# A change to a kernel

A Trainium2 kernel in raw Bass. Each change is traced through the code before it is run; then its result is given, and at the end why.

## The inputs

From the reference program:

~~~python
D_MODEL = 1024
BATCH = 1
SEQ = 512
DEPTH = 1
N_HEADS = 8
N_KV_HEADS = 2
HEAD_DIM = 64
GQA_GROUP = N_HEADS // N_KV_HEADS
ATTN_DIM = N_HEADS * HEAD_DIM
KV_DIM = N_KV_HEADS * HEAD_DIM
WINDOW = 128
ATTN_BLOCK = 128
ROT_DIM = HEAD_DIM // 4
ROPE_THETA = 500000.0
CONV_DIM = D_MODEL // 2
CONV_WIDTH = 3
SPLIT_SIZES = (ATTN_DIM, KV_DIM, KV_DIM, CONV_DIM, CONV_DIM, CONV_DIM, D_MODEL, D_MODEL)
PROJ_WIDTH = sum(SPLIT_SIZES)
SPLIT_POINTS = tuple(int(v) for v in np.cumsum(SPLIT_SIZES)[:-1])
N_GROUPS = 4
EXPERTS_PER_GROUP = 8
N_EXPERTS = N_GROUPS * EXPERTS_PER_GROUP
TOP_K = 2
D_FF_EXPERT = D_MODEL // 4
MOE_BLOCK = 128
NORM_EPS = 1e-6
MASK_VALUE = -1e30
DEPTH_2 = 2
GRID_W = 64
Q_BLOCK = 128
ROPE_THETA_2 = 10000.0
EPS = 1e-6
A_HEADS = 8
A_KV_HEADS = 2
B_HEADS = 8
B_Q_RANK = 384
B_KV_RANK = 256
B_NOPE = 64
B_ROPE = 32
B_V = 64
C_HEADS = 16
C_WIN_ROWS = 8
C_WIN_COLS = 16
D_FF = 4 * D_MODEL
A_Q = A_HEADS * HEAD_DIM
A_KV = A_KV_HEADS * HEAD_DIM
def setup_inputs(seed=0):
    out = dict(first_inputs(seed))
    for name, value in second_inputs(seed + 1).items():
        if name != "x":
            out[name + "_2"] = value
    return out
def setup_inputs(seed=0):
    import zlib
    import numpy as np
    out = dict(_drawn_inputs(seed))
    spreads = {}
    factors = {'q_norm_g': 7.567,
     'k_norm_g': 8.0,
     'attn_sink': 8.0,
     'b_router_group': 7.907,
     'b_router_expert': 5.142,
     'norm_mix_2': 4.155,
     'ev_a_q_norm_2': 8.0,
     'ev_a_k_norm_2': 8.0,
     'ev_b_q_norm_2': 8.0,
     'ev_b_kv_norm_2': 8.0,
     'od_rpb_2': 7.115}
    for name, (base, spread) in spreads.items():
        noise = np.random.default_rng([zlib.crc32(name.encode()), seed]).standard_normal(out[name].shape)
        drawn = base * np.exp(spread * noise) if base else spread * noise
        out[name] = __import__('jax').numpy.asarray(drawn.astype(out[name].dtype))
    for name, factor in factors.items():
        out[name] = (out[name] * factor).astype(out[name].dtype)
    return out
~~~

## The kernel

This version passes the check below. Parts that the changes do not touch are left out, as marked.

~~~python
from contextlib import ExitStack
import numpy as np
import concourse.bass as bass
from concourse import mybir
F = mybir.dt.float32
R = mybir.dt.float32r
I32 = mybir.dt.int32
U32 = mybir.dt.uint32
ALU = mybir.AluOpType
ACT = mybir.ActivationFunctionType
AX = mybir.AxisListType.X
T = 512
# ... lines 13 to 30 left out
def after(e, sem, n):
    if n > 0:
        e.wait_ge(sem, n)
# ... lines 34 to 53 left out
def program(nc, A):
    ctx = ExitStack()
    with ctx:
        def sem(name):
            return ctx.enter_context(nc.semaphore(name))
        def at(name, shape, dt, kb):
            return nc.alloc_sbuf_tensor_at(name, shape, dt, offset=BASE + int(kb * KB))
        banks = ctx.enter_context(nc.psum_tensor("bank", [128, 8, 512], F))
        bank = [banks[:, i, :] for i in range(8)]
# ... lines 63 to 65 left out
        whi = [at(f"whi{i}", [128, 1024], R, k) for i, k in enumerate((104, 112, 116))]
        wlo = [at(f"wlo{i}", [128, 1024], R, k) for i, k in enumerate((108, 120, 124))]
        ident = at("ident", [128, 128], F, 128)
# ... lines 69 to 77 left out
        bro = at("bro", [128, 36], F, 133.25)
        wr = at("wr", [128, 8, 36], F, 133.5)
        nsink = at("nsink", [128, 8], F, 134.625)
        GO = at("GO", [128, 4, 32], F, 134.75)
        fl = at("fl", [128, 1], F, 135.25)
        fli = at("fli", [1, 1], I32, 135.375)
        tok = at("tok", [128, 8, 2], F, 135.5)
        rbc = at("rbc", [128, T], F, 136)
        acc = at("acc", [128, T], F, 138)
        tm = [at(f"tm{i}", [128, T], F, 140 + 2 * i) for i in range(2)]
        rc, fcol, gslot, tslot = keep[:, 0:4], keep[:, 16:20], keep[:, 24:40], keep[:, 40:42]
        consts = ((ident, "c_ident"), (ones, "c_ones"), (bones, "c_bones"), (permB, "c_permB"), (triu, "c_triu"),
                  (io64, "c_io64"), (tok, "c_tok"), (bro, "b_router"), (wr, "w_router"))
        qF = at("qF", [128, 4, T], F, 144)
        kF = at("kF", [128, T], F, 152)
        vF = at("vF", [128, 4, 128], F, 154)
# ... lines 94 to 100 stand in the diff
        PTF = [[at("PTF0", [128, 5, 256], F, 174), at("PTF1", [128, 5, 256], F, 187.5)],
               [at("PTF2", [128, 5, 256], F, 192.5), at("PTF3", [128, 5, 256], F, 197.5)]]
        PbF = [at(f"PbF{i}", [128, 384], F, k) for i, k in enumerate((138, 139.5, 141, 142.5, 156, 157.5))]
        M1 = at("M1", [128, 2, 8, T], R, 144)
        gm = [at(f"gm{i}", [128, T], F, 176 + 2 * i) for i in range(8)]
        XG = at("XG", [128, 8, T], F, 176)
        g2 = vec[:, VEC_G2:VEC_G2 + 8]
        GU = [at(f"GU{i}", [128, 8, 512], F, k) for i, k in enumerate((64, 144, 16, 32, 80, 176, 112))]
        DN = [at(f"DN{i}", [128, 2, 1024], F, k) for i, k in enumerate((48, 56, 96, 104, 192, 168))]
        lgs = at("lgs", [36, T], F, 200)
        rows = [at(f"rows{b}", [128, D], F, 160 + 4 * b) for b in range(4)]
        onehot = at("onehot", [128, 8, CAP], F, 200)
        M = at("M", [128, 8, 3, NE], F, 136)
        hb = [at(f"hb{i}", [128, D], F, k) for i, k in enumerate((140, 164))]
        hT = at("hT", [128, 8, 128], F, 160)
        yb = [at(f"yb{i}", [128, D], F, k) for i, k in enumerate((136, 200))]
        hid = at("hid", [128, 256], F, 133.5)
        hidT = at("hidT", [128, 2, 128], F, 204)
        YG = [[at(f"YG{k}{b}", [128, D], F, n + 4 * b) for b in range(4)] for k, n in enumerate((144, 64))]
        place = at("place", [128, T], F, 205)
        pick = [at(f"pick{q}", [128, T], R, 192 + 2 * q) for q in range(2)]
        yhi, ylo = ([at(f"y{n}{q}", [128, D], R, k) for q, k in enumerate(ks)]
                    for n, ks in (("hi", (168, 164)), ("lo", (172, 160))))
# ... lines 124 to 134 left out
            return t
        L = small("L", 4, 36)
        best = {n: [small(n + c, 4, 1 if c in "mi" else w) for c in ("m", "d", "x", "i", "o")]
                for n, w in (("g", 4), ("u", 8), ("v", 8))}
        gd, gs, pg = small("gd", 4, 4), small("gs", 4, 1), small("pg", 4, 1)
        ei4, ein, e2, osum = small("ei4", 4, 4, 8), small("ein", 4, 8), small("e2", 4, 8), small("osum", 4, 8)
        dd, ex = small("dd", 4, 1), small("ex", 4, 1)
        AK, AS = small("AK", 2, 4, 32), small("AS", 4, 32)
        tmp, rr, ok = small("tmp", 2, 4, 32), small("rr", 2, 4), small("ok", 2, 4)
        dn, gt, gk, gov = small("dn", 4, 1), small("gt", 2, 4), small("gk", 2, 4), small("gov", 2, 4)
        flag = small("flag", 8)
        ropeA = at("ropeA", [128, 2, T], F, 156)
        ropeB = [at("ropeB0", [128, T], F, 160), at("ropeB1", [128, T], F, 204)]
        turnQ = [at(f"turnQ{i}", [128, T], F, 156 + 2 * i) for i in range(2)]
        qA = at("qA", [128, 4, T], F, 144)
        kA = at("kA", [128, T], F, 152)
# ... lines 151 to 157 stand in the diff
        PTA = [[at("PTA0", [128, 4, T], F, 162), at("PTA1", [128, 4, T], F, 170)],
               [at("PTA2", [128, 4, T], F, 26), at("PTA3", [128, 4, T], F, 34)]]
        PbA = [at(f"PbA{i}", [128, T], F, k) for i, k in enumerate((56, 58, 60, 62, 72, 138))]
        qB = [at(f"qB{i}", [128, T], F, k) for i, k in enumerate((16, 18, 20, 22, 24, 42, 44, 46))]
        kB = at("kB", [128, 8, T], F, 162)
        vB = at("vB", [128, 4, T], F, 144)
        PTB = [[at("PTB0", [128, 4, T], F, 26), at("PTB1", [128, 4, T], F, 34)],
               [at("PTB2", [128, 4, T], F, 188), at("PTB3", [128, 4, T], F, 196)]]
        PbB = [at(f"PbB{i}", [128, T], F, k) for i, k in enumerate((178, 180, 182, 184, 186, 204, 152, 154))]
        U = at("U", [128, 2, 8, T], R, 144)
        fu = [at(f"fu{i}", [128, T], F, 176 + 2 * i) for i in range(4)]
        qC = at("qC", [128, 8, T], F, 144)
        kC = at("kC", [128, 8, T], F, 160)
        vC = at("vC", [128, 4, D], F, 176)
        rb8 = at("rb8", [128, T], F, 196)
        bia = [at(f"bia{i}", [128, 896], F, 192 + 3.5 * i) for i in range(2)]
        PTC = [[at("PTC0", [128, 4, T], F, 48), at("PTC1", [128, 4, T], F, 56)],
               [at("PTC2", [128, 4, T], F, 64), at("PTC3", [128, 4, T], F, 72)]]
        PbC = [at(f"PbC{i}", [128, 384], F, k) for i, k in enumerate((199.25, 200.75, 202.25, 203.75, 205.25, 138, 139.5, 141))]
# ... lines 177 to 184 left out
        for n, (name, w) in enumerate(VECS):
# ... lines 186 to 224 left out
        s_hi, s_lo, s_tile, s_free = sem("split_hi"), sem("split_lo"), sem("tile_done"), sem("bank_freed")
        s_hhi, s_hlo, s_wr = sem("scaled_hi"), sem("scaled_lo"), sem("router_scaled")
        s_sq, s_acc, s_ssq, s_rexp, s_rbc = sem("squared"), sem("squares_added"), sem("square_sum"), sem("root_first"), sem("root")
        s_zsq, s_bones, s_hrt, s_hrt2, s_qn = sem("head_squared"), sem("head_sum"), sem("head_root"), sem("head_root2"), sem("head_normed")
        s_perm, s_cos, s_sin, s_rope = sem("turned"), sem("by_cos"), sem("by_sin"), sem("rotated")
        s_part = [sem(f"s_partners{i}") for i in range(2)]
        s_vt, s_vnat = sem("v_turned"), sem("v_natural")
# ... lines 232 to 257 left out
        def product(e, c, n, tiles):
            e.wait_ge(s_lo, c + 1)
            count = len(tiles)
            for k, (hi, lo) in enumerate(tiles):
# ... lines 262 to 284 left out
        def turn_four(e, out, src, idn, w=128):
            for b in range(4):
                last = e.transpose(out[:, b * w:(b + 1) * w], src(b), idn)
            return last
        def head_sum(e, i, g, s):
            e.wait_ge(s_zsq, g + 1)
            after(e, s_qn, g - 1)
            e.matmul(bank[4 + i % 2][:, :], bones[:, :], s[:, :], start=True, stop=True).then_inc(s_bones, 1)
        def heads_tensor(e, h, q, k, v, v_ready, ready, PT, Pb):
# ... lines 294 to 309 left out
            for t in range(h.end):
# ... lines 311 to 321 left out
                if u >= 0:
                    pi, b = h.step(u)
                    lo, hi = h.kbs[b]
                    for hd in range(2):
# ... lines 326 to 329 left out
                        for j in range(hi - lo):
                            last = e.transpose(out[:, j * 128:(j + 1) * 128], pb[:, j * 128:(j + 1) * 128], ident[:, :])
                        last.then_inc(s_tr, 1)
                    if pi:
                        values(pi - 1, (b,))
            yield h.end
            values(h.pairs - 1, range(4))
        def n_tiles(Hn):
            return [(Hn[:, 0, i, :], Hn[:, 1, i, :]) for i in range(8)]
        def tensor_front(e):
            n1 = n_tiles(H[0])
            products(e, (0,), (0,), n1, 0, 4, s_hlo, 0)
            products(e, (1,), (1,), n1, 0, 4, s_hlo, 0)
            products(e, (0, 1), (0, 1), n1, 4, 8, s_hlo, 0)
            product(e, 2, 2, n1)
            e.wait_ge(s_const, 144)
            square_sum(e, 0)
# ... lines 347 to 359 stand in the diff
                    e.wait_ge(s_free, 9)
            for t in heads_tensor(
                    e, hF, lambda pi, hd, b: qF[64 * hd:64 * hd + 64, pi, b * 128:(b + 1) * 128],
                    lambda pi, hd, lo, hi: kF[64 * hd:64 * hd + 64, lo * 128:hi * 128],
                    lambda pi, kb, hd: vF[:, kb, 64 * hd:64 * hd + 64], lambda pi: e.wait_ge(s_vnat, 1), ready, PTF, PbF):
                if t < hF.end:
                    c = 10 + t // 2
                    if t % 2 == 0:
                        e.wait_ge(s_free, c - 2 if c >= 12 else 8)
                    slices(e, c, conv_bank(c), n1, 4 * (t % 2), 4 * (t % 2) + 4)
                else:
                    e.wait_ge(s_mx, 32)
                    product(e, GATE + 1, 0, n1)
            at_tiles = [(attn_hi(k), attn_lo(k)) for k in range(4)]
            cv_tiles = [(conv_hi(k), conv_lo(k)) for k in range(4)]
            for i in range(8):
                for j, tiles in enumerate((n1, n1, cv_tiles, at_tiles)):
# ... lines 377 to 386 left out
                    after(e, s_free, max(c - 7, GATE + 1) if c > GATE + 6 else 0)
# ... lines 388 to 407 left out
            turn_four(e, bank[6], lambda b: lgs[:, b * 128:(b + 1) * 128], ident[0:36, 0:36], 36).then_inc(s_lg, 1)
            e.wait_ge(s_free, OUT1 + 8)
            for n in range(8):
                b, hf = n // 2, n % 2
                after(e, s_rows, n - 3)
                for k in range(4):
                    last = e.transpose(bank[n % 4][:, k * 128:(k + 1) * 128], X[:, 4 * hf + k, b * 128:(b + 1) * 128],
                                       ident[:, :])
# ... lines 416 to 434 left out
        def turn_rows_tensor(e, p):
            e.wait_ge(s_hb[p % 2], 16 * (p // 2 + 1))
            for hf in range(2):
# ... lines 438 to 441 left out
                for k in range(4):
                    i = 4 * hf + k
                    last = e.transpose(bank[hf][:, k * 128:(k + 1) * 128], hb[p % 2][:, i * 128:(i + 1) * 128], ident[:, :])
                last.then_inc(s_ht, 1)
        def tensor_experts(e, p0, p1):
            if p0 == 0:
                turn_rows_tensor(e, 0)
            for p in range(p0, p1):
# ... lines 450 to 453 left out
                after(e, s_hid, p - 1)
# ... lines 455 to 464 left out
                after(e, s_hidT, p)
                e.transpose(bank[4][:, 0:128], hid[:, 0:128], ident[:, :])
                e.transpose(bank[4][:, 128:256], hid[:, 128:256], ident[:, :]).then_inc(s_hidt, 1)
# ... lines 468 to 470 left out
                for h2 in range(2):
                    after(e, s_yv if h2 else s_ya, p)
# ... lines 473 to 477 left out
        def tensor_combine(e):
            for b, hf in ((0, 0), (1, 0), (0, 1), (1, 1), (2, 0), (2, 1), (3, 0), (3, 1)):
# ... lines 480 to 487 left out
                for i in range(4 * hf, 4 * hf + 4):
                    e.matmul(bank[i][:, b * 128:(b + 1) * 128], YG[0][b][:, i * 128:(i + 1) * 128], ident[:, :],
# ... lines 490 to 499 left out
        def tensor_rest(e):
# ... lines 501 to 506 left out
            for n in range(8):
                after(e, r_xg, n - 3)
                for k in range(4):
                    i = 4 * (n % 2) + k
                    last = e.transpose(ups[n % 4][:, k * 128:(k + 1) * 128], orow[n // 2][:, i * 128:(i + 1) * 128], ident[:, :])
                last.then_inc(r_xt, 1)
            e.wait_ge(r_xg, 8)
            for x in range(NE):
                s = x % 2
                e.wait_ge(r_dg, x + 1)
                after(e, r_hid, 2 * x)
                e.matmul(gate[:, :], ones[:, :], odg[:, :], start=True, stop=True).then_inc(r_gate, 1)
                e.wait_ge(r_w[s], 32 * (x // 2 + 1))
                for m in range(2):
                    for j in range(2):
                        after(e, r_took, 4 * (x - 1) + 2 * m + j + 1)
                        for k in range(8):
                            last = e.matmul(ups[2 * m + j][:, :], oGU[s][:, k, (2 * j + m) * 128:(2 * j + m + 1) * 128],
                                            XG[:, k, :], start=k == 0, stop=k == 7)
                        last.then_inc(r_mm, 1)
                e.wait_ge(r_hid, 2 * x + 2)
                for i in range(8):
                    n = (8 * x + i) % 3
                    after(e, r_add, 8 * x + i - 2)
                    for k in range(2):
                        last = e.matmul(outs[n][:, :], oDN[:, k, i * 128:(i + 1) * 128], oa[k][:, :],
                                        start=k == 0, stop=k == 1)
                    last.then_inc(r_down, 1)
            e.wait_ge(r_add, 8 * NE)
        def tensor_back(e):
            n3 = n_tiles(H[0])
            e.wait_ge(s_comb, 3)
            products(e, (58, 59, 60), (0, 1, 2), n3, 0, 8, s_hlo, 8)
            square_sum(e, 2)
            for i in range(5):
# ... lines 542 to 554 stand in the diff
                if pi == hd == b == 0:
                    e.wait_ge(s_rope, 10)
                    e.wait_ge(s_free, 67)
            for t in heads_tensor(
                    e, hA, lambda pi, hd, b: qA[64 * hd:64 * hd + 64, pi, b * 128:(b + 1) * 128],
                    lambda pi, hd, lo, hi: kA[64 * hd:64 * hd + 64, lo * 128:hi * 128],
                    lambda pi, kb, hd: vA[:, kb, 64 * hd:64 * hd + 64], lambda pi: e.wait_ge(s_vnat, 2), ready_a, PTA, PbA):
                if t in (0, 1):
                    if t == 0:
                        e.wait_ge(s_free, 66)
                    slices(e, 68, late_bank(68), n3, 4 * t, 4 * t + 4)
                if t in (2, 3, 4):
                    slices(e, ROT, late_bank(ROT), n3, 3 * t - 6, min(3 * t - 3, 8))
                if t == 4:
                    e.wait_ge(s_free, 69)
                    for a in range(2):
                        e.wait_ge(s_fsum, 2 + a)
# ... lines 572 to 600 left out
            for t in heads_tensor(
# ... lines 602 to 605 left out
                if t == 1:
                    e.wait_ge(s_lo, UV + 1)
                    for b, n in enumerate(UV_BANKS):
# ... lines 609 to 633 left out
            def value_tile(i):
                e.wait_ge(s_free, freed(QKV + 16 + i))
                after(e, s_vnat, i if i >= 2 else 0)
                turn_four(e, bank[4 + i % 2], lambda b: tm[i % 2][:, b * 128:(b + 1) * 128], ident[:, :]).then_inc(s_vt, 1)
# ... lines 638 to 667 left out
            def turn_out(b, hf):
                n = out_bank(b, hf)
                for k in range(4):
                    last = e.transpose(bank[n][:, k * 128:(k + 1) * 128], X[:, 4 * hf + k, b * 128:(b + 1) * 128], ident[:, :])
# ... lines 672 to 724 left out
        def split_hi(e, last):
            while act_split[0] <= min(last, END - 1):
# ... lines 727 to 729 left out
                after(e, s_tile, c - 2)
# ... lines 731 to 733 left out
                act_split[0] += 1
        def scale_hi(e, n, i, Hn, gname):
            e.activation(Hn[:, 0, i, :], X[:, i, :], ACT.Identity, bias=0.0, scale=col(gname, i)).then_inc(s_hhi, 1)
        def square(e, j, i):
            if i == 0:
                after(e, s_ssq, j)
                e.activation(acc[:, :], X[:, 0, :], ACT.Square).then_inc(s_sq, 1)
            else:
                after(e, s_acc, 7 * j + i - 2 if i > 2 else 7 * j)
                e.activation(tm[i % 2][:, :], X[:, i, :], ACT.Square).then_inc(s_sq, 1)
        def root(e, j, n, fine):
            e.wait_ge(s_ssq, j + 1)
            own_act.add(e.activation(rbc[:, :], bank[n][:, :], ACT.Ln, bias=col("eps"), scale=1.0 / D))
            e.wait_ge(own_act.sem, own_act.n)
            e.activation(rbc[:, :], rbc[:, :], ACT.Exp, scale=-0.5).then_inc(s_rexp if fine else s_rbc, 1)
            if fine:
# ... lines 750 to 758 stand in the diff
            e.activation(s[:, :], s[:, :], ACT.Exp, scale=-0.5).then_inc(s_hrt, 1)
            if fine:
                e.wait_ge(s_hrt, g + 1)
                e.activation(Z[2][i % 2][:, :], s[:, :], ACT.Square).then_inc(s_hrt2, 1)
        def heads_scalar(e, h, PT, Pb, hi_out, view=None):
            def out(pi):
                src = bank[h.out_banks[pi % len(h.out_banks)]][:, :]
                e.wait_ge(s_pv, h.pair0 + pi + 1)
                e.copy(hi_out(pi), view(src) if view else src).then_inc(s_oh, 1)
            for t in range(h.end):
                if t < h.n:
                    pi, b = h.step(t)
                    lo, hi = h.kbs[b]
                    nk = (hi - lo) * 128
                    s = st[t % 4]
                    for hd in range(2):
                        pb = Pb[(2 * t + hd) % len(Pb)]
                        e.wait_ge(s_mx, h.unit0 + 2 * t + hd + 1)
                        if 2 * t >= len(Pb) and not h.mask:
                            e.wait_ge(s_tr, h.unit0 + 2 * t + hd + 1 - len(Pb))
                        src = pb if h.mask else bank[h.scores(t) + hd]
                        e.activation(pb[:, 0:nk], src[:, 0:nk], ACT.Exp, bias=s[:, hd:hd + 1],
# ... lines 781 to 799 left out
        def scalar_front(e):
# ... lines 801 to 812 left out
            head_square(e, 0, 0, ZF)
            for i in range(5):
                split_hi(e, 5 + i)
                if i < 4:
                    e.wait_ge(s_free, i + 2)
                    head_square(e, i + 1, i + 1, ZF)
                head_root(e, i, i, ZF, False)
# ... lines 820 to 870 left out
        def scalar_experts(e, p0, p1):
# ... lines 872 to 878 left out
            for p in range(p0, p1):
                e.wait_ge(s_up, p + 1)
                after(e, s_hidt, p)
                e.activation(hid[:, :], bank[2 + p % 2][:, 0:256], ACT.Silu).then_inc(s_silu, 1)
                e.wait_ge(s_dnm, 2 * p + 1)
                after(e, s_y[p % 2], 16 * (p // 2))
# ... lines 885 to 907 left out
        def scalar_back(e):
# ... lines 909 to 918 left out
            head_square(e, 0, 5, ZA)
            for i in range(5):
                split_hi(e, 63 + i)
                if i < 4:
                    e.wait_ge(s_free, 58 + i + 2)
                    head_square(e, i + 1, 5 + i + 1, ZA)
                head_root(e, i, 5 + i, ZA, True)
            def factor_in(i):
# ... lines 927 to 934 left out
                e.activation(dst[:, :], src, ACT.Square).then_inc(s_ch, 1)
# ... lines 936 to 939 left out
            for t in heads_scalar(e, hA, PTA, PbA, lambda i: H[1][:, 0, i, :]):
# ... lines 941 to 954 left out
                if t == hA.end:
                    for odd in range(2):
                        p0 = 0 if odd else 64
                        e.wait_ge(s_rope, 11)
# ... lines 959 to 1004 left out
        def ffn_scalar(e, f0, j, Hn, gname):
            root(e, j, 7, False)
            for q in range(4):
                for i in range(8):
# ... lines 1009 to 1014 left out
                    after(e, s_ulo, g - 1)
                    e.activation(b[:, :], a[:, :], ACT.Square).then_inc(s_usq, 1)
# ... lines 1017 to 1042 left out
            e.wait_ge(s_hhi, n + i + 1)
            e.scalar_tensor_tensor(Hn[:, 1, i, :], X[:, i, :], col(gname, i), Hn[:, 0, i, :].bitcast(F),
                                   ALU.mult, ALU.subtract).then_inc(s_hlo, 1)
        def add_square(e, j, i):
            if i:
                e.wait_ge(s_sq, 8 * j + i + 1)
                after(e, s_acc, 7 * j + i - 1)
                e.tensor_tensor(acc[:, :], acc[:, :], tm[i % 2][:, :], ALU.add).then_inc(s_acc, 1)
        def own(e, instruction):
            own_vec.add(instruction)
            e.wait_ge(own_vec.sem, own_vec.n)
        def newton(e, total, n, y2, y, out):
            own(e, e.scalar_tensor_tensor(y2[:, :], total[:, :], n * EPS, y2[:, :], ALU.add, ALU.mult))
            own(e, e.tensor_scalar(y2[:, :], y2[:, :], -0.5 / n, 1.5, ALU.mult, ALU.add))
            return e.tensor_tensor(out[:, :], y[:, :], y2[:, :], ALU.mult)
        def fine_root(e, k, n):
            e.wait_ge(s_rexp, 2 * k)
# ... lines 1060 to 1069 stand in the diff
            else:
                e.wait_ge(s_hrt, g + 1)
            e.scalar_tensor_tensor(m[:, :], z[:, :], col(gname), s[:, :], ALU.mult, ALU.mult).then_inc(s_qn, 1)
        def rotate(e, i, g, sin, z, s, out):
            e.wait_ge(s_part[i % 2], 64 * (i // 2 + 1 + (3 - i % 2 if g >= 5 else 0)))
            e.tensor_tensor(s[:, :], s[:, :], sin, ALU.mult).then_inc(s_sin, 1)
            add_rotated(e, g, z, s, out)
        def add_rotated(e, g, z, s, out):
            e.wait_ge(s_cos, g + 1)
            e.wait_ge(s_sin, g + 1)
            e.tensor_tensor(out, z[:, :], s[:, :], ALU.add).then_inc(s_rope, 1)
        def natural(e, n, g, out, w=128):
            e.wait_ge(s_vt, g + 1)
            e.tensor_copy(out, bank[n][:, 0:4 * w].rearrange("p (a b) -> p a b", b=w)).then_inc(s_vnat, 1)
        def heads_vector(e, h, PT, Pb, mask, mask_ready, lo_out, hi_in, view=None):
            def out(pi):
                src = bank[h.out_banks[pi % len(h.out_banks)]][:, :]
# ... lines 1087 to 1139 left out
        def residual(e, c, n):
            e.wait_ge(s_tile, c + 1)
            after(e, s_free, freed(c) - 1)
            i = n[1]
            e.tensor_tensor(X[:, i, :], X[:, i, :], bank[n[0]][:, :], ALU.add).then_inc(s_free, 1)
        def vector_front(e):
            e.wait_ge(s_vec, 16)
            own(e, e.tensor_scalar(nsink[:, :], vec[:, VEC["sink"]:VEC["sink"] + 8], -1.0, None, ALU.mult))
            own(e, e.tensor_scalar(col("akg"), col("akg"), 0.125, None, ALU.mult))
            for i in range(8):
                scale_lo(e, 0, i, H[0], "g1")
                if i in (0, 3, 6):
                    split_lo(e, i // 3)
            for i in range(8):
                add_square(e, 0, i)
            split_lo(e, 4)
            e.wait_ge(s_rbc, 1)
# ... lines 1157 to 1168 stand in the diff
            def conv_take(c):
                i, j = divmod(c - CONV, 3)
                u, (ta, tb, tc) = upad[i % 2], cf[3 * (i % 2):3 * (i % 2) + 3]
                src = bank[conv_bank(c)][:, :]
                e.wait_ge(s_tile, c + 1)
                if j == 0:
                    after(e, s_clo, i - 1)
                    e.tensor_tensor(ta[:, :], src, rbc[:, :], ALU.mult).then_inc(s_free, 1)
                elif j == 1:
                    e.tensor_tensor(tb[:, :], src, rbc[:, :], ALU.mult).then_inc(s_free, 1)
                    e.wait_ge(s_free, c + 1)
                    e.tensor_tensor(u[:, 1:T + 1], ta[:, :], tb[:, :], ALU.mult).then_inc(s_u, 1)
                else:
                    e.wait_ge(s_cv1, i + 1)
                    e.wait_ge(s_u, i + 1)
                    own(e, e.scalar_tensor_tensor(ta[:, :], u[:, 0:T], col("cv0", i), tc[:, :], ALU.mult, ALU.add))
                    own(e, e.scalar_tensor_tensor(tb[:, :], u[:, 2:T + 2], col("cv2", i), ta[:, :], ALU.mult, ALU.add))
                    e.tensor_tensor(tc[:, :], src, rbc[:, :], ALU.mult).then_inc(s_free, 1)
                    e.wait_ge(s_free, c + 1)
                    e.tensor_tensor(ta[:, :], tc[:, :], tb[:, :], ALU.mult).then_inc(s_cv, 1)
            def conv_rest(i):
                e.wait_ge(s_chi, i + 1)
                e.tensor_tensor(conv_lo(i), cf[3 * (i % 2)][:, :], conv_hi(i).bitcast(F), ALU.subtract).then_inc(s_clo, 1)
# ... lines 1192 to 1198 stand in the diff
                                  lambda pi, hd, b: None, attn_lo, attn_hi):
                if t == 0:
                    conv_rest(0)
                    conv_take(9)
                if t == 1:
                    natural(e, 5, 0, vF[:, :, :])
                if t in (6, 12):
                    conv_rest(t // 6)
                if t % 2 == 0 and 2 <= t <= 16:
                    conv_take(9 + t // 2)
                if t % 2:
                    split_lo(e, 12 + t // 2)
                if t == hF.end:
                    conv_rest(3)
                    split_lo(e, GATE + 3)
            for i in range(8):
# ... lines 1215 to 1221 left out
                after(e, s_mlo, i - 1)
                e.tensor_tensor(ga[:, :], bank[ng[0]][:, :], rbc[:, :], ALU.mult).then_inc(s_free, 1)
                e.wait_ge(s_tile, c + 2)
                e.tensor_tensor(gc[:, :], bank[ng[1]][:, :], rbc[:, :], ALU.mult).then_inc(s_free, 1)
# ... lines 1226 to 1328 left out
        def vector_experts(e, p0, p1):
            if p0 == 0:
                turn_rows_vector(e, 0)
            for p in range(p0, p1):
# ... lines 1333 to 1337 left out
                after(e, s_dnm, 2 * p)
                e.tensor_copy(hidT[:, :, :], bank[4][:, 0:256].rearrange("p (k q) -> p k q", q=128)).then_inc(s_hidT, 1)
                if p < NP - 1:
                    e.wait_ge(s_dnm, 2 * p + 2)
                    after(e, s_y[p % 2], 16 * (p // 2))
# ... lines 1343 to 1368 left out
        def vector_rest(e):
# ... lines 1370 to 1381 left out
            for x in range(NE):
                after(e, r_gate, x)
                for b in range(4):
                    last = e.tensor_scalar(odg[:, b * 128:(b + 1) * 128], ident[:, :], GO[:, b, x:x + 1], None, ALU.mult)
                last.then_inc(r_dg, 1)
                for m in range(2):
# ... lines 1388 to 1390 left out
                    after(e, r_down, 8 * x)
# ... lines 1392 to 1396 left out
                    settle(e.tensor_tensor(b[:, :], b[:, :], bank[0][:, :], ALU.mult))
                    e.wait_ge(r_silu, 2 * x + m + 1)
                    e.tensor_tensor(a[:, :], a[:, :], b[:, :], ALU.mult).then_inc(r_hid, 1)
                for i in range(8):
                    e.wait_ge(r_down, 8 * x + i + 1)
                    after(e, r_add, 8 * x + i)
                    e.tensor_tensor(X[:, i, :], X[:, i, :], bank[5 + (8 * x + i) % 3][:, :], ALU.add).then_inc(r_add, 1)
            e.wait_ge(r_add, 8 * NE)
        def vector_back(e):
            for i in range(6, 8):
                scale_lo(e, 8, i, H[0], "gm0")
            for i in range(8):
                add_square(e, 2, i)
            split_lo(e, 63)
            fine_root(e, 1, 7)
            e.wait_ge(s_rbc, 3)
# ... lines 1413 to 1424 stand in the diff
                e.scalar_tensor_tensor(CH[:, 1, i, :], bank[late_bank(c)][:, :], col("bg", i), CH[:, 0, i, :].bitcast(F),
                                       ALU.mult, ALU.subtract).then_inc(s_free, 1)
                if i not in (0, 3):
                    a = 0 if i < 3 else 1
                    after(e, s_fsum, 1 if i == 2 else 0)
                    e.tensor_tensor(facc[a][:, :], facc[a][:, :], tm[i % 2][:, :], ALU.add).then_inc(s_fsum, 1)
            def factor_root(a, step):
                w = (384, 256)[a]
                if step == 0:
                    e.wait_ge(s_froot, a + 1)
                    own(e, e.tensor_tensor(r2[:, :], fq[a][:, :], fq[a][:, :], ALU.mult))
                elif step == 1:
                    own(e, e.scalar_tensor_tensor(r2[:, :], facc[a][:, :], w * EPS, r2[:, :], ALU.add, ALU.mult))
                elif step == 2:
                    own(e, e.tensor_scalar(r2[:, :], r2[:, :], -0.5 / w, 1.5, ALU.mult, ALU.add))
                elif step == 3:
                    own(e, e.tensor_tensor(fq[a][:, :], fq[a][:, :], r2[:, :], ALU.mult))
                else:
                    e.tensor_tensor(fq[a][:, :], fq[a][:, :], rbc[:, :], ALU.mult).then_inc(s_frdy, 1)
# ... lines 1444 to 1450 stand in the diff
                    split_lo(e, ROT)
                if t == 1:
                    natural(e, 5, 1, vA[:, :, :])
                    factor_take(3)
                if t in (2, 3):
                    split_lo(e, ROT + t - 1)
                if t == 3:
                    factor_take(4)
                if t == 4:
                    own(e, e.tensor_tensor(r2[:, :], rbc[:, :], rbc[:, :], ALU.mult))
                if t == 5:
                    e.wait_ge(s_tile, ROT + 1)
                    e.tensor_tensor(KR[:, :], bank[late_bank(ROT)][:, :], rbc[:, :], ALU.mult).then_inc(s_free, 1)
                    for a in range(2):
                        e.wait_ge(s_fac, a + 1)
                        e.tensor_tensor(facc[a][:, :], bank[2 + a][:, :], r2[:, :], ALU.mult).then_inc(s_fmean, 1)
# ... lines 1467 to 1518 left out
            own(e, e.tensor_scalar(rb8[:, :], rbc[:, :], 0.125, None, ALU.mult))
            def value_take(i):
                e.wait_ge(s_tile, QKV + 16 + i + 1)
                after(e, s_vnat, i + 1 if i >= 2 else 0)
                n = 7 if i == 7 else i % 4
                e.tensor_tensor(blocked(tm[i % 2][:, :]), by_row(bank[n][:, :]), by_row(rbc[:, :]),
# ... lines 1525 to 1527 left out
            for i in range(23):
# ... lines 1529 to 1534 left out
                if i < 16:
                    dst = (qC if i < 8 else kC)[:, i % 8, :]
                    e.wait_ge(s_tile, c + 1)
                    e.tensor_tensor(blocked(dst), by_row(bank[i % 4][:, :]), by_row((rb8 if i < 8 else rbc)[:, :]),
# ... lines 1539 to 1571 left out
        def ffn_vector(e, f0, j, Hn, gname, n):
            e.wait_ge(s_rbc, j + 1)
            for q in range(4):
                for i in range(8):
# ... lines 1576 to 1580 left out
                    after(e, s_usq, g - 1)
                    e.scalar_tensor_tensor(a[:, :], bank[i % 4][:, :], 0.0, rbc[:, :], ALU.max, ALU.mult).then_inc(s_free, 1)
# ... lines 1583 to 1590 left out
                            scale_lo(e, n, i, Hn, gname)
                        if Hn is not None or i < 7:
                            add_square(e, j + 1, i)
        def rotate_cos(e, i, g, cos, m, z):
            e.wait_ge(s_qn if g < 10 else s_free, g + 1 if g < 10 else ROT + 1)
            e.tensor_tensor(z[:, :], m[:, :], cos, ALU.mult).then_inc(s_cos, 1)
        def heads_pool(e, h, Pb):
            for t in range(h.n):
                lo, hi = h.kbs[h.step(t)[1]]
                nk = (hi - lo) * 128
                e.wait_ge(s_rs, h.step0 + t + 1)
                for hd in range(2):
                    pb = Pb[(2 * t + hd) % len(Pb)]
                    e.tensor_scalar(pb[:, 0:nk], pb[:, 0:nk], st[t % 4][:, 4 + hd:5 + hd], 1.0, ALU.mult,
                                    ALU.mult).then_inc(s_nm, 1)
                yield t
        def gpsimd_front(e):
# ... lines 1608 to 1614 stand in the diff
            e.memset(hb[0][:, :], 0.0).then_inc(s_zset, 1)
            e.wait_ge(s_zset, 2)
            e.wait_ge(s_hrow, 64)
            e.wait_ge(s_idx, 2)
            gather(e, 0)
            e.memset(hb[1][:, :], 0.0).then_inc(s_zset, 1)
            e.wait_ge(s_zset, 3)
            gather(e, 1)
        def gather(e, p):
            e.indirect_dma_start(
                out=hb[p % 2][:, :], out_offset=None, in_=A["hrow"],
                in_offset=bass.IndirectOffsetOnAxis(ap=idx[:, 0, p:p + 1], axis=0), bounds_check=T - 1,
                oob_is_err=False).then_inc(s_hb[p % 2], 16)
        def gpsimd_experts(e):
            e.wait_ge(s_zero, 128)
            for p in range(NP):
                if p + 2 < NP:
                    e.wait_ge(s_ht, 2 * p + 2)
                    gather(e, p + 2)
                if p + 2 >= NP:
                    continue
                e.wait_ge(s_ya, p + 1)
                e.wait_ge(s_yv, p + 1)
                e.indirect_dma_start(
                    out=A["ybuf"], out_offset=bass.IndirectOffsetOnAxis(ap=idx[:, 1, p:p + 1], axis=0),
                    in_=yb[p % 2][:, :], in_offset=None, bounds_check=2 * T - 1, oob_is_err=False).then_inc(s_y[p % 2], 16)
            e.wait_ge(s_flag, 1)
        def gpsimd_combine(e):
            low(e, 0, 0)
            low(e, 0, 1)
            for b in range(2):
                e.wait_ge(s_yg[b], 32)
                for hf in range(2):
                    add_both(e, b, hf).then_inc(s_wp, 1)
# ... lines 1649 to 1655 stand in the diff
                    rotate_cos(e, 1, 10, ropeB[0][:, :], KR, tm[0])
            for h, Pb in ((hB, PbB), (hC, PbC)):
                for t in heads_pool(e, h, Pb):
                    pass
        chunks = [(A["w1_in"][i], 8, 128) for i in range(6)]
        chunks += [(A["w1_conv"][i], 8, 128) for i in range(12)]
        for i in range(8):
            chunks += [(A["w1_ga"][i], 8, 128), (A["w1_gc"][i], 8, 128), (A["w1_cp"][i], 4, 128), (A["w1_ap"][i], 4, 128)]
        chunks += [(A["w1_out"][i], 8, 128) for i in range(8)]
        chunks += [(A["w2_in"][i], 8, 128) for i in range(6)] + [(A["w2_c"][i], 8, 128) for i in range(5)]
        chunks += [(A["w2_kr"][0], 8, 128)] + [(A["w2_uq"][i], 3, 128) for i in range(8)]
        chunks += [(A["w2_uk"][i], 2, 128) for i in range(4)] + [(A["w2_uv"], 2, 512)]
        chunks += [(A["w2_evo"][i], 8, 128) for i in range(8)]
        for l in range(2):
            if l:
                chunks += [(A["w2_qkv"][i], 8, 128) for i in range(24)] + [(A["w2_odo"][i], 8, 128) for i in range(8)]
            for q in range(4):
                chunks += [(A[f"w_up{l}"][8 * q + i], 8, 128) for i in range(8)]
                chunks += [(A[f"w_down{l}"][8 * q + i], 8, 128) for i in range(8)]
        xT = A["xT"].rearrange("p (k t) -> p k t", t=T)
        sent = [0]
        def load(e, last):
            while sent[0] <= min(last, END - 1):
                c = sent[0]
                ap, kt, m = chunks[c]
                if c < IN2 or c >= IN2 + 6:
                    after(e, s_lo, c - 5)
                elif c == IN2:
                    e.wait_ge(s_dnm, 2 * NP - 4)
                e.dma_start(raw[c % 6][:, 0:kt * m], ap).then_inc(s_raw[c % 6], 16)
# ... lines 1686 to 1692 stand in the diff
        def load_gu(e, x):
            e.dma_start(GU[x % 7][:, :, :], A["w_gu"][x].rearrange("p (k n) -> p k n", n=512)).then_inc(s_gu[x % 7], 16)
        def load_half(e, x, hf, landed):
            e.dma_start(GU[x % 7][:, 4 * hf:4 * hf + 4, :],
                        A["w_gu"][x].rearrange("p (k n) -> p k n", n=512)[:, 4 * hf:4 * hf + 4, :]).then_inc(landed, 16)
        def load_dn(e, x):
            e.dma_start(DN[x % 6][:, :, :], A["w_dn"][x].rearrange("p (k n) -> p k n", n=1024)).then_inc(s_dn[x % 6], 16)
        def sync_front(e):
            e.dma_start(vec[:], A["vec"]).then_inc(s_vec, 16)
            for i in range(8):
                e.dma_start(X[:, i, :], xT[:, i, :]).then_inc(s_x[i], 16)
                if i % 3 == 0:
                    load(e, i // 3)
            for tile, name in consts:
                src = A[name]
                if name == "w_router":
                    src = src.rearrange("p (k n) -> p k n", n=36)
# ... lines 1710 to 1713 left out
            e.dma_start(ropeF[:, :, :], A["c_ropeF"].rearrange("p (a t) -> p a t", a=2)).then_inc(s_tab, 16)
            e.dma_start(maskF[:, :], A["c_maskF"]).then_inc(s_tab, 16)
            for i in range(5):
                load(e, 9 + i)
                partners(e, i, i, ZF, 8)
# ... lines 1719 to 1777 left out
        def sync_rest(e):
# ... lines 1779 to 1782 left out
            for x in range(NE):
                s = x % 2
                after(e, r_down, 8 * (x - 1))
# ... lines 1786 to 1788 left out
                after(e, r_down, 8 * x)
                e.dma_start(oDN[:, :, :], A["w_dn"][x].rearrange("p (k n) -> p k n", n=1024)).then_inc(r_w[s], 16)
            e.wait_ge(r_add, 8 * NE)
        def sync_back(e):
            e.wait_ge(s_comb, 8)
            e.dma_start(ropeA[:, :, :], A["c_ropeA"].rearrange("p (a t) -> p a t", a=2)).then_inc(s_tab, 16)
            for i in range(5):
                load(e, 67 + i)
                partners(e, i, 5 + i, ZA, 32)
            load(e, LOWC + 10)
            e.wait_ge(s_rope, 10)
# ... lines 1800 to 1857 left out
VECS = [("eps", 1), ("g1", 8), ("g2", 8), ("gm0", 8), ("gf0", 8), ("gm1", 8), ("gf1", 8), ("gfin", 8),
        ("qg", 1), ("kg", 1), ("aqg", 1), ("akg", 1), ("sink", 8), ("cv0", 4), ("cv1", 4),
        ("cv2", 4), ("cvb", 4), ("bg", 5)]
A_HEAD = np.r_[0:16, 32:48, 16:32, 48:64]
def tables():
# ... lines 1863 to 1909 left out
    for i, p in enumerate((64, 0)):
# ... lines 1911 to 1917 left out
def layout(v):
# ... lines 1919 to 1990 left out
    for n, s in (("qg", "q_norm_g"), ("kg", "k_norm_g"), ("aqg", "ev_a_q_norm_2"), ("akg", "ev_a_k_norm_2")):
        g = arr(s)[0]
        if n in ("aqg", "akg"):
# ... lines 1994 to 2022 left out
~~~

## The check

Each version is built for the chip and then run in the instruction-level simulator with its race detector on. The run must end, and the outputs must be finite and agree with the reference within bounds. A version can fail by a data race, a semaphore race, a deadlock, NaN or inf, wrong values, a read of memory that it has not written, or a refusal by the build. The simulator fills memory that was never written with NaN and refuses most reads of bytes that still belong to an earlier tile. The race detector takes semaphore waits and drains, with what follows from them, as order. Queue order serves between TensorE's matmuls and transposes, except in the row-tile case below; on another engine it does not order a compute instruction's write after an earlier compute instruction's read, whatever the distance. It also counts as data races, when nothing orders them, two engines on one PSUM bank and 32-partition quadrant, reads included; two matmuls from different row tiles of one tiling mode into one bank and quadrant; and two Pool instructions in which different Q7 cores both read or both write the same 16 partitions, the cores being counted from each operand's start partition. A wait on an engine's compute instruction covers its earlier compute instructions. Most reads of SBUF or PSUM bytes last written under another tensor's name are refused, padding included.

## Change 1, to the kernel above

~~~diff
--- before.py
+++ after.py
@@ -94,7 +94,8 @@
         ropeF = at("ropeF", [128, 2, T], F, 156)
         maskF = at("maskF", [128, 384], F, 160)
         zero = at("zero", [128, 1024], F, 203)
-        ZF = [[at(f"q{n}{i}", [128, T], F, k + 2 * i) for i in range(2)] for n, k in (("z", 188), ("s", 192), ("n", 196))]
+        ZF = [[at(f"q{n}{i}", [128, T], F, k) for i, k in enumerate(ks)]
+              for n, ks in (("z", (188, 190, 179)), ("s", (192, 194, 181)), ("n", (196, 198)))]
         upad = [at(f"upad{i}", [128, T + 2], F, 183 + 2.25 * i) for i in range(2)]
         cf = [at(f"cf{i}", [128, T], F, 162 + 2 * i) for i in range(6)]
         H1 = H[1][:, :, :, :].rearrange("p a k t -> p (a k) t")
@@ -151,7 +152,8 @@
         vA = at("vA", [128, 4, 128], F, 154)
         CH = at("CH", [128, 2, 5, T], R, 182)
         KR = at("KR", [128, T], F, 202)
-        ZA = [[at(f"w{n}{i}", [128, T], F, k + 2 * i) for i in range(2)] for n, k in (("z", 162), ("s", 166), ("n", 170))]
+        ZA = [[at(f"w{n}{i}", [128, T], F, k) for i, k in enumerate(ks)]
+              for n, ks in (("z", (162, 164, 174)), ("s", (166, 168, 176)), ("n", (170, 172)))]
         facc = [at(f"facc{i}", [128, T], F, 76 + 2 * i) for i in range(2)]
         r2 = at("r2", [128, T], F, 74)
         fq = [at(f"fq{i}", [128, T], F, 178 + 2 * i) for i in range(2)]
@@ -347,13 +349,13 @@
             for i in range(5):
                 after(e, s_free, i)
                 product(e, 3 + i, (3 + i) % 4, n1)
-                head_sum(e, i, i, ZF[1][i % 2])
+                head_sum(e, i, i, ZF[1][i % 3])
             e.wait_ge(s_free, 5)
             product(e, 8, conv_bank(8), n1)
             e.wait_ge(s_free, 7)
             product(e, 9, conv_bank(9), n1)
             e.wait_ge(s_qn, 4)
-            turn_four(e, bank[5], lambda b: ZF[0][1][:, b * 128:(b + 1) * 128], ident[:, :]).then_inc(s_vt, 1)
+            turn_four(e, bank[5], lambda b: ZF[0][2][:, b * 128:(b + 1) * 128], ident[:, :]).then_inc(s_vt, 1)
             def ready(pi, hd, b):
                 if pi == hd == b == 0:
                     e.wait_ge(s_rope, 5)
@@ -542,13 +544,13 @@
                 if i:
                     e.wait_ge(s_free, 58 + i)
                 product(e, 61 + i, (3 + i) % 4, n3)
-                head_sum(e, i, 5 + i, ZA[1][i % 2])
+                head_sum(e, i, 5 + i, ZA[1][i % 3])
             e.wait_ge(s_free, 63)
             product(e, 66, late_bank(66), n3)
             e.wait_ge(s_free, 65)
             product(e, 67, late_bank(67), n3)
             e.wait_ge(s_qn, 9)
-            turn_four(e, bank[5], lambda b: ZA[0][1][:, b * 128:(b + 1) * 128], ident[:, :]).then_inc(s_vt, 1)
+            turn_four(e, bank[5], lambda b: ZA[0][2][:, b * 128:(b + 1) * 128], ident[:, :]).then_inc(s_vt, 1)
             cq = [(CH[:, 0, k, :], CH[:, 1, k, :]) for k in range(3)]
             ckv = [(CH[:, 0, k, :], CH[:, 1, k, :]) for k in range(3, 5)]
             def ready_a(pi, hd, b):
@@ -750,9 +752,9 @@
                 e.wait_ge(s_rexp, 1 if j == 2 else 3)
                 e.activation(acc[:, :], rbc[:, :], ACT.Square).then_inc(s_rexp, 1)
         def head_square(e, i, g, Z):
-            e.activation(Z[1][i % 2][:, :], Z[0][i % 2][:, :], ACT.Square).then_inc(s_zsq, 1)
+            e.activation(Z[1][i % 3][:, :], Z[0][i % 3][:, :], ACT.Square).then_inc(s_zsq, 1)
         def head_root(e, i, g, Z, fine):
-            s = Z[1][i % 2]
+            s = Z[1][i % 3]
             e.wait_ge(s_bones, g + 1)
             own_act.add(e.activation(s[:, :], bank[4 + i % 2][:, :], ACT.Ln, bias=col("eps"), scale=1.0 / 64))
             e.wait_ge(own_act.sem, own_act.n)
@@ -1060,10 +1062,10 @@
             newton(e, bank[n], D, acc, rbc, rbc).then_inc(s_rbc, 1)
         def head_in(e, c, i, g, Z, n):
             e.wait_ge(s_tile, c + 1)
-            after(e, s_rope, g - 1)
-            e.tensor_tensor(Z[0][i % 2][:, :], bank[n][:, :], rbc[:, :], ALU.mult).then_inc(s_free, 1)
+            after(e, s_rope, g - 2)
+            e.tensor_tensor(Z[0][i % 3][:, :], bank[n][:, :], rbc[:, :], ALU.mult).then_inc(s_free, 1)
         def head_scale(e, i, g, Z, gname, fine):
-            z, s, m = (t[i % 2] for t in Z)
+            z, s, m = Z[0][i % 3], Z[1][i % 3], Z[2][i % 2]
             if fine:
                 e.wait_ge(s_hrt2, g - 4)
                 own(e, newton(e, bank[4 + i % 2], 64, m, s, s))
@@ -1157,12 +1159,12 @@
             head_in(e, 0, 0, 0, ZF, 0)
             for i in range(5):
                 split_lo(e, 5 + i)
+                head_in(e, i + 1, i + 1, i + 1, ZF, (i + 1) % 4)
+                head_scale(e, i, i, ZF, "qg" if i < 4 else "kg", False)
                 if i >= 1:
                     if i == 1:
                         e.wait_ge(s_tab, 32)
-                    rotate(e, i - 1, i - 1, ropeF[:, 1, :], ZF[0][(i - 1) % 2], ZF[1][(i - 1) % 2], qF[:, i - 1, :])
-                head_in(e, i + 1, i + 1, i + 1, ZF, (i + 1) % 4)
-                head_scale(e, i, i, ZF, "qg" if i < 4 else "kg", False)
+                    rotate(e, i - 1, i - 1, ropeF[:, 1, :], ZF[0][(i - 1) % 3], ZF[1][(i - 1) % 3], qF[:, i - 1, :])
             for i in range(2):
                 own(e, e.memset(upad[i][:, 0:1], 0.0))
                 own(e, e.memset(upad[i][:, T + 1:T + 2], 0.0))
@@ -1192,7 +1194,7 @@
             conv_take(6)
             conv_take(7)
             split_lo(e, 10)
-            rotate(e, 4, 4, ropeF[:, 1, :], ZF[0][0], ZF[1][0], kF[:, :])
+            rotate(e, 4, 4, ropeF[:, 1, :], ZF[0][1], ZF[1][1], kF[:, :])
             conv_take(8)
             split_lo(e, 11)
             for t in heads_vector(e, hF, PTF, PbF, lambda hd, b: maskF[:, 128 if b == 0 else 0:256 if b == 3 else 384],
@@ -1413,12 +1415,12 @@
             head_in(e, 58, 0, 5, ZA, 0)
             for i in range(5):
                 split_lo(e, 61 + i + 2)
+                head_in(e, 59 + i, i + 1, 6 + i, ZA, (i + 1) % 4)
+                head_scale(e, i, 5 + i, ZA, "aqg" if i < 4 else "akg", True)
                 if i >= 1:
                     if i == 1:
                         e.wait_ge(s_tab, 64)
-                    rotate(e, i - 1, 5 + i - 1, ropeA[:, 1, :], ZA[0][(i - 1) % 2], ZA[1][(i - 1) % 2], qA[:, i - 1, :])
-                head_in(e, 59 + i, i + 1, 6 + i, ZA, (i + 1) % 4)
-                head_scale(e, i, 5 + i, ZA, "aqg" if i < 4 else "akg", True)
+                    rotate(e, i - 1, 5 + i - 1, ropeA[:, 1, :], ZA[0][(i - 1) % 3], ZA[1][(i - 1) % 3], qA[:, i - 1, :])
             def factor_take(i):
                 c = LOWC + i
                 e.wait_ge(s_ch, 2 * i + 2)
@@ -1444,7 +1446,7 @@
             for i in range(3):
                 split_lo(e, LOWC + i + 2)
                 if i == 2:
-                    rotate(e, 4, 9, ropeA[:, 1, :], ZA[0][0], ZA[1][0], kA[:, :])
+                    rotate(e, 4, 9, ropeA[:, 1, :], ZA[0][1], ZA[1][1], kA[:, :])
                 factor_take(i)
             for t in heads_vector(e, hA, PTA, PbA, None, None, lambda i: H[1][:, 1, i, :], lambda i: H[1][:, 0, i, :]):
                 if t == 0:
@@ -1608,7 +1610,7 @@
             e.memset(zero[:, :], 0.0).then_inc(s_zset, 1)
             e.wait_ge(s_tab, 32)
             for i in range(5):
-                rotate_cos(e, i, i, ropeF[:, 0, :], ZF[2][i % 2], ZF[0][i % 2])
+                rotate_cos(e, i, i, ropeF[:, 0, :], ZF[2][i % 2], ZF[0][i % 3])
             for t in heads_pool(e, hF, PbF):
                 pass
             e.wait_ge(s_acc, 14)
@@ -1649,7 +1651,7 @@
         def gpsimd_back(e):
             e.wait_ge(s_tab, 64)
             for i in range(5):
-                rotate_cos(e, i, 5 + i, ropeA[:, 0, :], ZA[2][i % 2], ZA[0][i % 2])
+                rotate_cos(e, i, 5 + i, ropeA[:, 0, :], ZA[2][i % 2], ZA[0][i % 3])
             for t in heads_pool(e, hA, PbA):
                 if t == 5:
                     e.wait_ge(s_tabB, 32)
@@ -1686,7 +1688,7 @@
                 sent[0] += 1
         def partners(e, i, g, Z, n):
             e.wait_ge(s_qn, g + 1)
-            m, s = Z[2][i % 2], Z[1][i % 2]
+            m, s = Z[2][i % 2], Z[1][i % 3]
             for p in (0, 64):
                 e.dma_start(s[p:p + n, :], m[p + n:p + 2 * n, :]).then_inc(s_part[i % 2], 16)
                 e.dma_start(s[p + n:p + 2 * n, :], m[p:p + n, :]).then_inc(s_part[i % 2], 16)
~~~

### Trace

1. The diff, hunk by hunk.
- ZF: third z at 179 KB and third s at 181; n keeps 196 and 198.
- ZA: third z at 174 and third s at 176; n keeps 170 and 172.
- tensor_front and tensor_back: head_sum reads s by `i % 3`, and the V transpose reads Z[0][2].
- head_square and head_root: s by `i % 3`; Z[2] is still `i % 2`.
- head_in: waits for s_rope at g - 2 instead of g - 1, z by `i % 3`.
- head_scale: z and s by 3, m by 2.
- vector_front and vector_back: in each trip rotate(i-1) moves behind head_in(i+1) and head_scale(i). The final rotates read slot 1.
- rotate_cos: m by 2, z by 3. partners: m by 2, s by 3; s_part stays at two semaphores.

2. Space in front. Each new buffer takes 512 * 4 = 2 KB, so z2 is 179-181 and s2 is 181-183. PTF0 is 5 * 256 * 4 = 5 KB at 174-179, cf ends at 174, and upad0 starts at 183. No printed neighbour of this phase overlaps. The gm and XG tiles at 176 belong to other phases.

3. Space in back. z2 is 174-176 and s2 is 176-178; fq begins at 178, n1 ends at 174. PTA1 (170-178) lies over z2, s2 and both n tiles. Could a PTA1 write meet the V transpose's read of z2? PTA writes follow TensorE transposes issued after that `turn_four`, and matmuls complete in program order, so those transposes close it. Earlier users of 172-178 include ylo0 and expert weights, which TensorE reads before product 58; head_in waits for `s_tile, c + 1`, which covers them.

4. Indices. V is i = 5, and 5 % 3 = 2, matching `ZF[0][2]`. K is i = 4, and 4 % 3 = 1, matching `ZF[0][1], ZF[1][1]`. Is V written before TensorE reads it? In front head_in(5) brings s_free to 6 and TensorE has waited for 7. In back it brings s_free to 64 and TensorE has waited for 65. Both hold.

5. Reuse of z and s. The slot of i was last used by i - 3. In front, head_in with g = 3 waits for s_rope 1, which is rotate(0); g = 4 waits for 2; g = 5 waits for 3. In back g = 8 waits for 6, which is rotate index 0. head_square(i+1) on ScalarE waits for s_free from head_in(i+1), so its write of s follows the same rotation. z and s are sound.

6. s_part with two semaphores. partners(i+2) increments the semaphore of rotate(i) after s_qn of head_scale(i+2). VectorE issues rotate(i) in trip i+1, ahead of head_scale(i+2) in trip i+2. Its wait of 64 * (i // 2 + 1 ...) is therefore met by partners(i) alone. For i = 0, s_part[0] cannot pass 64 before VectorE has waited for it.

7. m written by VectorE. head_scale(i) writes Z[2][i % 2], last read by the DMAs of partners(i-2) and by Pool's rotate_cos(i-2). rotate(i-2), in trip i-1, waits for `s_part` in full and for `s_cos`, and stands before head_scale(i) in VectorE's stream. For i = 2 that is rotate(0) in trip 1. Closed for VectorE, and in front, with fine False, VectorE is the only writer of m.

8. m written by ScalarE in back. With fine True head_root adds `e.activation(Z[2][i % 2][:, :], s[:, :], ACT.Square)`. What orders this write after partners(i-2) and rotate_cos(i-2)? The ScalarE loop is:
`if i < 4: e.wait_ge(s_free, 58 + i + 2)`, then head_square(i+1), then head_root(i).
Trip i = 2: s_free 62 is head_in(3), g = 8, which waited for s_rope 6, so rotate(0) is done, and with it DMA reads and Pool reads of n0. Ordered.
Trip i = 3: s_free 63 is head_in(4), g = 9, which waited for s_rope 7, so rotate(1) is done. n1 is free for head_root(3).
Trip i = 4: there is no s_free wait. The last one is 63, which covers rotations up to index 1. head_root(4) writes n0 (4 % 2 = 0), whose last readers are partners(2) and rotate_cos(2). Rotation index 2 would be needed.

9. Does anything else supply that order? In the new VectorE order, trip 3 is split_lo(66), head_in(4), head_scale(3), rotate(2). Thus the wait for `s_part[0]` of partners(2) and for s_cos 8 comes after head_in(4). In the old order rotate(2) came before head_in(4), and head_in(4) waited for s_rope 8; s_free 63 then carried it.
Other waits of ScalarE on the way:
- `s_bones, g + 1` = 10, from TensorE's head_sum(4). That needs s_zsq 10 (ScalarE itself, after s_free 63), s_qn 8 (head_scale(2), which lets the readers start but does not finish them), s_free 62, and s_lo 66 for product 65 (split_lo(65), trip 2).
- s_hrt 10 and own_act are ScalarE's own.
- split_hi(67) has `after(e, s_tile, c - 2)` = 65, which lies within TensorE's work up to product 64. Lines 727-729 and 731-733 are left out. Any s_lo value they could wait for without waiting on split 67 itself comes at the latest from split_lo(66), which opens trip 3, before rotate(2).
- A wait on chunk 67's load would reach sync's `load(e, 67)` before partners(0), so it says nothing of partners(2).

10. What the reads look like. partners(2) waits for s_qn 8, then issues four DMAs with source m = wn0. The completion semaphore is the ordering that an author has for them, as the Trainium skill's DMA page says, and rotate(2) is the first to wait for it. The ScalarE Square of head_root(4) writes wn0 with neither on its path. head_in(5) does wait for s_rope 8, but ScalarE has no wait on s_free 64 before head_root(4).

11. The remaining places. Is there a deadlock from the move? head_scale(i) needs head_root(i), which needs head_in(i+1); head_in stands before head_scale. rotate(i-1) needs partners(i-1) and cos(i-1), both released by s_qn already given. The TensorE wait of head_sum(i) for s_qn g - 1 is head_scale(i-2). No cycle. Bank 4 or 5 is rewritten by head_sum(i) after head_scale(i-2) has read it, unchanged. The V transpose into bank 5 follows s_qn 4 or 9, thus head_scale(3). Operands keep their shapes and engines.

12. Weighing. Placement, the triple slots of z and s, the semaphore counts and the front half hold. The back half leaves one unordered pair: the ScalarE write of wn0 in head_root(4) against the reads of wn0 by the partners(2) DMAs and by Pool's rotate_cos(2). The missing order holds on every schedule for a detector that goes by waits, even when timing would keep the values right. The forecast is a data race in SBUF, with no earlier fault seen.

Verdict before the run: it fails with a data race (chance of passing: 5 in 100).

### Result

The version failed with a data race.

~~~text
RaceCondition: Single-core race (core 0)
WRITE(wn0_235) without proper synchronization with prior op READ(wn0_235) which is Pool instruction #84, but this WRITE is only synchronized with Pool instructions through #83.
Prior Instruction I-19475 :  PL TensorTensor wait:S[head_normed]>=8 out=[dt.float32@wz2_231_set:[[512, 128], [1, 512]]] in=[dt.float32@wn0_235_set:[[512, 128], [1, 512]], dt.float32@ropeA_219_set:[[1024, 128], [1, 512]]] op=AluOpType.mult  update:S[by_cos]++1
Current Instruction I-15846 : ACT Activation wait:S[head_root]>=10 out=[dt.float32@wn0_235_set:[[512, 128], [1, 512]]] in=[dt.float32@ws1_233_set:[[512, 128], [1, 512]], 0, 1, 0] func=ActivationFunctionType.Square  update:S[head_root2]++1
~~~

## Trying a fix

Steps 8 to 10 found this fault: the WRITE is `head_root(4)`'s Square into wn0 at `head_root` 10; the READ is Pool's `rotate_cos(2)`, #84, released by `head_normed` 8, ordered only through #83. ScalarE must wait for `rotate(2)`, `s_rope` 8, which also covers the DMA reads.

~~~diff
--- before.py
+++ after.py
@@ -762,4 +762,5 @@
             if fine:
                 e.wait_ge(s_hrt, g + 1)
+                e.wait_ge(s_rope, g - 1)
                 e.activation(Z[2][i % 2][:, :], s[:, :], ACT.Square).then_inc(s_hrt2, 1)
         def heads_scalar(e, h, PT, Pb, hi_out, view=None):
~~~

For g = 7, 8 and 9 the wait asks for `s_rope` 6, 7 and 8, the rotation that used the same m slot, after its `s_cos` and `s_part` waits. For g = 5 and 6 the front's five rotations suffice. No cycle: `rotate(i-2)` stands before `head_scale(i)` and needs only roots up to `head_root(i-1)`. The remaining risk is a second race in left-out lines around the new slots. Chance of passing: 88 in 100.

The patched version passed the check.

The run confirms the forecast for the simulator; the patched version was not run on a chip. The patch cures the fault. At g = 5 to 8 ScalarE already had the order that the new wait asks for, so only g = 9 gains any. There the Square of `head_root(4)` gives up its overlap with `rotate(2)`. All of change 1 stays, and the printed code shows no other place to mend.

## Why change 1 failed

The rule comes from the check: a write needs a synchronised order after an earlier read on another engine. The Trainium skill's overview likewise calls unsynced concurrent access to the same memory a real hazard, so a chip is exposed too; whether timing ever brings the write early enough was not run. Before the change `rotate(2)` stood ahead of `head_in(4)` in VectorE's stream, and `head_in(4)` also waited for `s_rope` 8; ScalarE's wait for `s_free` 63 carried that order to the Square. The place in the stream was enough by itself, since a wait on an engine's compute instruction covers its earlier compute instructions and the waits that the engine had passed before it, here `rotate(2)`'s on `s_part` and `s_cos`. Change 1 gave up both: it moved `rotate(2)` behind `head_in(4)` and loosened the wait to `s_rope` 7.

The trace in hindsight. The trace's forecast was right. Step 8 decided it by naming both readers and finding no `s_free` wait in trip 4; step 9 showed what the old order had supplied. One remark in step 11 is true of the back half only: in front, with `fine` False, `head_scale` does not read bank 4 or 5. There the bank is read by the Ln of `head_root(i-2)`, and the order still holds, because `head_scale(i-2)` waits for `s_hrt` before it gives `s_qn`.

Step 9's remark on `split_hi` and step 3's account of earlier users rest partly on left-out lines. The message settles the first for the Pool read, and the pass of the patched version settles the doubts on space and deadlock for the simulator.

The second pair, the partners(2) DMAs reading `wn0`, is not named by the message, but the printed waits leave it open too. In the patched version `s_rope` 8 follows `s_part[0]`, which closes it.

To carry over. When some buffers of a rotating set grow and waits are loosened or instructions moved to match, recheck every writer of the buffers that did not grow, above all one on another engine that got its order only through those waits or the old instruction order.
